# A change to a kernel

A Trainium2 kernel in raw Bass. Each change is traced through the code before it is run; then its result is given, and at the end why.

## The inputs

From the reference program:

~~~python
D_MODEL = 1024
BATCH = 1
SEQ = 256
DEPTH = 1
PLE_DIM = 256
MLA_HEADS = 8
MLA_NOPE_DIM = 64
MLA_ROPE_DIM = 32
MLA_V_DIM = 64
Q_LORA_RANK = 384
KV_LORA_RANK = 256
SB_HEADS = 8
SB_HEAD_DIM = 64
MLA_WIDTH = MLA_HEADS * MLA_V_DIM
SB_WIDTH = SB_HEADS * SB_HEAD_DIM
MIX_WIDTH = MLA_WIDTH + SB_WIDTH
IN_SPLITS = (Q_LORA_RANK,
             Q_LORA_RANK + KV_LORA_RANK,
             Q_LORA_RANK + KV_LORA_RANK + MLA_ROPE_DIM,
             Q_LORA_RANK + KV_LORA_RANK + MLA_ROPE_DIM + SB_WIDTH,
             Q_LORA_RANK + KV_LORA_RANK + MLA_ROPE_DIM + 2 * SB_WIDTH)
IN_COLS = Q_LORA_RANK + KV_LORA_RANK + MLA_ROPE_DIM + 3 * SB_WIDTH
ROPE_THETA = 10000.0
Q_BLOCK = 128
N_EXPERTS = 32
TOP_K = 4
D_FF = 1024
SWIGLU_LIMIT = 7.0
SWIGLU_ALPHA = 1.702
EXPERT_BLOCK = 128
RMS_EPS = 1e-6
MAX_POS_OFFSET = 4096
N_ATTN_HEADS = 8
HEAD_DIM = 64
D_ATTN = N_ATTN_HEADS * HEAD_DIM
MOBA_BLOCK = 256
MOBA_TOPK = 3
Q_CHUNK = 16
N_BUCKETS = 32
MAX_DISTANCE = 128
def setup_inputs(seed=0):
    out = dict(first_inputs(seed))
    for name, value in second_inputs(seed + 1).items():
        if name != "x":
            out[name + "_2"] = value
    return out
def setup_inputs(seed=0):
    import zlib
    import numpy as np
    out = dict(_drawn_inputs(seed))
    spreads = {}
    factors = {'b_gu': 8.0,
     'b_dn': 8.0,
     'g_ple': 6.768,
     'b_r_2': 23.438,
     'b_i_2': 8.0,
     'b_conv_ffn_2': 3.468}
    for name, (base, spread) in spreads.items():
        noise = np.random.default_rng([zlib.crc32(name.encode()), seed]).standard_normal(out[name].shape)
        drawn = base * np.exp(spread * noise) if base else spread * noise
        out[name] = __import__('jax').numpy.asarray(drawn.astype(out[name].dtype))
    for name, factor in factors.items():
        out[name] = (out[name] * factor).astype(out[name].dtype)
    return out
~~~

## The kernel

This version passes the check below. Parts that the changes do not touch are left out, as marked.

~~~python
import math
from contextlib import ExitStack
import numpy as np
import concourse.bass as bass
from concourse import mybir
F32 = mybir.dt.float32
F32R = mybir.dt.float32r
I32 = mybir.dt.int32
U32 = mybir.dt.uint32
ALU = mybir.AluOpType
ACT = mybir.ActivationFunctionType
AX = mybir.AxisListType
P = 128
T = 256
D = 1024
KD = D // P
NE = 32
CAP = 64
NSLOT = 8
SLOTW = 2048
NEG = -1.0e30
EPS = 1e-6
TWO_PI = 2.0 * math.pi
# ... lines 24 to 26 left out
MAGIC = 12582912.0
SBS = 64 ** -0.5
MLS = 96 ** -0.5
MORE = T // CAP - 1
MOST = 12
HIN = 14
OVX = 17
BDN = 5
EMB = 8
# ... lines 36 to 45 left out
def inv_freq_table():
    f = 10000.0 ** (-np.arange(0, 32, 2, dtype=np.float64) / 32)
    return f.astype(np.float32).reshape(1, 16)
class Events:
    def __init__(self, sem, **groups):
        self.sem, self.base, n = sem, {}, 0
        for name, k in groups.items():
            self.base[name] = n
            n += k
    def __getitem__(self, key):
        name, i = key
        return self.sem, self.base[name] + i + 1
class Steps:
    def __init__(self, sem):
        self.sem, self.n = sem, 0
    def up(self):
        self.n += 1
        return 1
    def now(self):
        return self.sem, self.n
class Banks:
    def __init__(self, full, out):
        self.full, self.out = full, out
        self.uses, self.next = [0] * 8, 0
    def take(self, b=None):
        if b is None:
            b = self.next
            self.next = (b + 1) % 8
        self.uses[b] += 1
        return b, self.uses[b] - 1
    def takes(self, n):
        return [self.take() for _ in range(n)]
    def out_before(self, use):
        return self.out[use[0]], use[1]
    def filled(self, use):
        return self.full[use[0]], use[1] + 1
    def emptied(self, use):
        return self.out[use[0]], use[1] + 1
def build_program(nc, I, out):
    ctx = ExitStack()
    with ctx:
        def sb(name, shape, dt=F32):
            return ctx.enter_context(nc.sbuf_tensor(name, shape, dt))
        def sem(name):
            return ctx.enter_context(nc.semaphore(name))
        def bc(ap, shape):
            return ap.broadcast_to(shape)
# ... lines 93 to 96 left out
        with nc.sbuf_tensor("W", [P, 2, 2, SLOTW], F32R) as W:
            pass
        W_rows = sb("W_rows", [P, 4 * SLOTW])
        with nc.sbuf_tensor("X", [P, 2, KD, T], F32R) as X:
            pass
        X_rows = sb("X_rows", [P, 2 * KD * T])
        one_hot = sb("one_hot", [P, 2, P], F32R)
# ... lines 104 to 110 left out
        ps = ctx.enter_context(nc.psum_tensor("ps", [P, 8, 512], F32))
        skew = nc.dram_tensor("skew", [8, 16, 512], F32, kind="Internal").ap()
# ... lines 113 to 119 left out
            return v
        def halves(buf):
            return (buf[:, 0:1024].rearrange("p (h k) -> p h k", h=8),
                    buf[:, 1024:3072].rearrange("p (h k) -> p h k", h=8))
        posi = sm[:, 318:320].bitcast(I32)
        invf, brt, iota = sm[:, 0:16], sm[:, 16:48], sm[:, 48:112]
        ss, rs = sm[:, 112:116], sm[:, 116:120]
        mx, rsum, onec, epsc = sm[:, 120:136], sm[:, 136:152], sm[:, 152:153], sm[:, 155:156]
        halfc = sm[:, 158:160]
        rqs, r0 = sm[:, 153:155], sm[:, 156:158]
        posm = sm[:, 160:224].rearrange("p (t e) -> p t e", t=2)
        gate = sm[:, 224:288].rearrange("p (t e) -> p t e", t=2)
        lam0, lam1, m1 = sm[:, 288:292], sm[:, 292:296], sm[:, 296:297]
        stage = ar(15360, 4, P)
        oht = ar(8192, 512)[0:33, :]
        rel = ar(8704, 16)[0:33, 0:8]
        qrow, krow = ar(0, 2, 768), ar(1536, 2, 768)
        qT, kT, vm = ar(3072, 8, T), ar(5120, 8, T), ar(7168, 2, 512)
        qsT, ksT, vs = ar(3072, 4, T), ar(4096, 4, T), ar(8192, 2, 512)
        SM, Z, L = ar(9216, 3072), ar(12288, 3072), ar(15360, 3072)
        prow = SM[:, 0:1344].rearrange("p (t n) -> p t n", t=2)
        rp = SM[:, 1344:1856].rearrange("p (a t h d) -> p a t h d", a=2, t=2, h=8)
        rk = SM[:, 1856:1984].rearrange("p (a t d) -> p a t d", a=4, t=2)
        cs = SM[:, 1984:2048].rearrange("p (a t d) -> p a t d", a=2, t=2)
        ang = SM[:, 2048:2080].rearrange("p (t d) -> p t d", t=2)
        ak = SM[:, 2080:2112].rearrange("p (t d) -> p t d", t=2)
        posf = SM[:, 2112:2114]
        R8 = u[0:8, 1, 512:1024]
        rsb1, dg1 = ar(5120, T), ar(5376, 2, P)
        PT, junk_a = ar(3072, 3072), ar(8192, 2, 512)
        sbh, mlh = u[:, :, 512:1024], u[:, :, 0:512]
        Z0, Z1 = halves(Z)
        L0, L1 = halves(L)
        S0, S1 = halves(SM)
        kh = krow.rearrange("p t (h d) -> p t h d", h=8)
        qh = qrow.rearrange("p t (h d) -> p t h d", h=8)
        vh = vm.rearrange("p t (h d) -> p t h d", h=8)
        Xf = X[:, :, :, :].rearrange("p a k t -> p (a k t)")
        Wf = W[:, :, :, :].rearrange("p a b n -> p (a b n)")
        Sr = [Xf[:, 512 * i:512 * i + 512].rearrange("p (t e s) -> p t e s", t=2, e=4) for i in range(2)]
        bgu2 = Xf[:, 1024:2048]
        yhi, ylo = ([Xf[:, 2048 + 1024 * j + 512 * i:2560 + 1024 * j + 512 * i] for i in range(2)] for j in range(2))
        S = [x.bitcast(F32) for x in Sr]
        junk_m = ar(2048, 1024)
        uhi, ulo = (Wf[:, 2048 * i:2048 * i + 2048].rearrange("p (t d) -> p t d", t=2) for i in range(2))
        GTr = [Wf[:, 6144 + 512 * i:6656 + 512 * i].rearrange("p (e t) -> p e t", e=2) for i in range(2)]
        Ex = [one_hot[:, i, :] for i in range(2)]
        Eoh, braw = ar(12192, 2, NE), ar(4096, 1024)
        xg = [ar(2048 + 2048 * i, KD, 4 * CAP) for i in range(2)]
        def by_rows(x):
            return x.rearrange("q (p i) -> q i p", i=4)
        glu, lin, sig, actv = (ar(6144 + 512 * i, 512) for i in range(4))
        uTp = ar(8192, 4, 512)
        actT = [ar(8192 + 512 * i, 4, P) for i in range(2)]
        yb = [ar(9216 + 512 * i, 512) for i in range(2)]
        lg, v8 = ar(10240, 2, NE), ar(10304, 2, 8)
        i8, f8, e8, z8 = ar(10320, 2, 8).bitcast(U32), ar(10336, 2, 8), ar(10352, 2, 4), ar(10360, 2)
        i32, tri, mk, oh = ar(10368, NE), ar(10400, P), ar(10528, 2, NE), ar(10592, 2, 4, NE)
        gT, gs, bdn = ar(10848, T), ar(11104, NE), ar(11136, D)
        Sg = msk[:, 0:2, :].rearrange("p t (e c s) -> p t e c s", e=2, c=2)
        over = posi[0:1, 0:1]
        bgo, xo, GTo = ar(12288, 2048), ar(14336, KD, CAP), ar(14848, T)
        So, Sgo = ar(15104, 2, CAP), ar(15232, 2, 2 * CAP)
        tb, gt, tt = (ar(15488 + 2 * MORE * NE * i, 2, MORE * NE) for i in range(3))
        wgu_o, wdn_o = ring[:, :, :], ring[:, 0:4, :].rearrange("p (c s) (k n) -> p c (s k) n", c=2, k=2)
        pp, prow2, pT, gfin = ar(0, 2, D), ar(9216, 2, 256), ar(9728, 2, T), ar(5120, 1024)
        Bb, PT3 = ar(0, 3072), ar(0, 3072)
        B0, B1 = halves(Bb)
        wbd = [ar(3072 + 512 * i, 4, P) for i in range(2)]
        S2 = ar(4096, 3072)
        T0, T1 = halves(S2)
        q2, k2 = ar(7168, 4, T), ar(8192, 4, T)
        rg, ig = ar(15360, 4, T), ar(16384, 4, T)
        rsb, dg = ar(17408, T), ar(17664, 2, P)
        gmix, gffn = ar(9216, 1024), ar(10240, 1024)
        v2 = ar(11264, 2, 512)
        xr, gr, xc = (ar(12288 + 1024 * i, 4, T) for i in range(3))
        junk = ar(15360, 2, D)
        uf = u[:, :, :].rearrange("p t d -> p (t d)")
        av, tv = (uf[:, 1024 * i:1024 * i + 1024].rearrange("p (c t) -> p c t", c=4) for i in range(2))
        o2 = junk[:, 0, :].rearrange("p (t d) -> p t d", t=2)
        fT = ar(0, 22, T)
        tmp = [ar(5632 + 256 * i, T) for i in range(8)]
        rows, used = {}, [0, 0, 0, 0]
        col0 = (0, 88, 176, 264)
        staged = []
        def vec(name, k):
            if name == "g_final":
                return I[name].rearrange("(k p) -> k p", p=P)
            return I[name].rearrange("a (k p) -> (a k) p", p=P)
        def stage_row(tile, name, src, n):
            rows[name] = (tile, used[tile])
            staged.append((tile, stage[used[tile]:used[tile] + n, tile, :], src))
            used[tile] += n
        stage_row(3, "g_attn", vec("g_attn", 8), 8)
        for name, k in (("g_cq", 3), ("g_ckv", 2), ("g_out_mla", 4), ("g_out_sb", 4), ("g_moe", 8),
                        ("g_ple", 8), ("g_pre_mix_2", 8), ("b_conv_lru_2", 4), ("b_r_2", 4), ("b_i_2", 4),
                        ("lam_2", 4), ("g_pre_ffn_2", 8), ("g_final", 8)):
            stage_row(0, name, vec(name, k), k)
        stage_row(0, "w_conv_lru_2", I["w_conv_lru_2"].rearrange("a j (k p) -> (a j k) p", p=P), 16)
        stage_row(1, "w_conv_ffn_2", I["w_conv_ffn_2"][0, 0:2].rearrange("j (k p) -> (j k) p", p=P), 88)
        stage_row(2, "w_conv_ffn_2b", I["w_conv_ffn_2"][0, 2:3].rearrange("j (k p) -> (j k) p", p=P), 44)
        stage_row(2, "b_conv_ffn_2", vec("b_conv_ffn_2", 44), 44)
        n_staged = [sum(t == tile for t, _, _ in staged) for tile in range(4)]
        def col(name, k=0):
            tile, r = rows[name]
            c = col0[tile] + r + k
            return cols[:, c:c + 1]
        places = [ring[:, i, :] for i in range(NSLOT)] + [ar(12288 + 2048 * i, 2048) for i in range(3)] + [ar(0, 2048)]
        places += [ar(4096, 2048), ar(6144, 2048), ar(8192, 2048), u[:, :, :].rearrange("p t d -> p (t d)")]
        members = {i: (i,) for i in range(len(places))}
        EARLY = (22, 23, 24)
        members.update({i: (i,) for i in EARLY})
        for i, v in enumerate([ring[:, 2 * j:2 * j + 2, :].rearrange("p a n -> p (a n)") for j in range(4)] + [ar(12288, 4096), ar(16384, 4096)]):
            members[len(places)] = (2 * i, 2 * i + 1) if i < 5 else (10, 15)
            places.append(v)
        places += [W_rows[:, 6144:8192], W_rows[:, 4096:6144], X_rows[:, 2048:4096]]
        PAIRS = [17, 20, 18, 21, 19, 16]
        loads, count, held = [], [0] * len(places), {}
        turn = {"order": list(range(NSLOT)), "at": 0}
        def take_turns(order):
            turn["order"], turn["at"] = order, 0
        def load(src, n_cols, place=None, **shape):
            i = place
            if place is None:
                i = turn["order"][turn["at"] % len(turn["order"])]
                turn["at"] += 1
            dst = places[i][:, 0:n_cols]
            if shape:
                dst = dst.rearrange("p (a b) -> p a b", **shape)
            count[i] += 1
            loads.append((dst, src, i, sorted({held[j] for j in members[i] if j in held}), count[i]))
            held.update({j: len(loads) - 1 for j in members[i]})
            return len(loads) - 1
        def slot(n, a=None):
            v = places[loads[n][2]]
            return v if a is None else v[:, 0:a[0] * a[1]].rearrange("p (a b) -> p a b", a=a[0])
        def kload(src, k0, nk, c0, nc_):
            return load(src[k0 * P:(k0 + nk) * P, c0:c0 + nc_].rearrange("(k p) n -> p k n", p=P), nk * nc_, a=nk)
        def cload(src, c0):
            return load(src[:, c0:c0 + 256].rearrange("(k p) n -> p k n", p=P), 2048, a=KD)
        w_in, w_o = I["w_in"][0], I["w_o"][0]
        L_qk = [cload(w_in, 672 + 256 * j) for j in range(4)]
        L_a = [kload(w_in, k, n, 0, 672) for k, n in ((0, 3), (3, 3), (6, 2))]
        L_v = [kload(w_in, 4 * j, 4, 1696, 512) for j in range(2)]
        L_uq = [kload(I["w_uq"][0], 0, 1, 0, 768), kload(I["w_uq"][0], 1, 2, 0, 768)]
        L_ukv = kload(I["w_ukv"][0], 0, 2, 0, 1024)
        L_o = {j: kload(w_o, 2 * j, 2, 0, 1024) for j in (2, 3, 0, 1)}
        L_gu, L_dn = {}, {}
        def gu_rows(x, m):
            c, i = m // 2, 2 * (m % 2)
            return I["w_gu"][0, x, 512 * c:512 * c + 512, :].rearrange("(p i) n -> p i n", i=4)[:, i:i + 2]
        def load_gu(x, k, place):
            L_gu.setdefault(x, {})[k] = load(gu_rows(x, k // 2)[:, k % 2], 2048, place=place)
        def load_gu_pair(x, m, place=None):
            n = load(gu_rows(x, m), 4096, place=place, a=2)
            L_gu.setdefault(x, {}).update({2 * m: n, 2 * m + 1: n})
        def dn_rows(x, c):
            return I["w_dn"][0, x, 512 * c:512 * c + 512, :].rearrange("(p i) n -> p i n", i=4)
        def load_dn_part(x, k, m, place=None):
            n = load(dn_rows(x, k // 4)[:, k % 4:k % 4 + m], 1024 * m, place=place, a=m)
            L_dn.setdefault(x, {}).update({k + i: (n, i, m) for i in range(m)})
        def load_dn(x):
            for k, m in [(0, 4), (4, 4)] if x < NE - 1 else [(0, 4), (4, 2), (6, 1), (7, 1)]:
                load_dn_part(x, k, m)
        load_gu_pair(0, 0, 16)
        load_gu_pair(0, 1, 17)
        load_gu_pair(1, 0, 20)
        load_dn_part(0, 0, 2, 11)
        load_gu_pair(1, 1, 18)
        load_gu(0, 4, 13)
        load_gu_pair(1, 2, 21)
        load_gu_pair(1, 3, 19)
        load_gu(0, 5, 12)
        load_gu(0, 6, 22)
        load_dn_part(0, 2, 2, 23)
        load_dn_part(0, 4, 2, 24)
        load_gu(0, 7, 14)
        load_dn_part(0, 6, 2, 0)
        take_turns(PAIRS)
        for x in range(2, NE):
            for m in range(KD // 2):
                load_gu_pair(x, m)
            load_dn(x - 1)
            if x == EMB:
                L_pp = load(I["w_ple_proj"][0].rearrange("(k p) n -> p k n", p=P), 2048, a=2)
        load_dn(NE - 1)
        first = turn["at"] % len(PAIRS)
        take_turns([i for j in PAIRS[first:] + PAIRS[:first] for i in members[j] if i < NSLOT])
        L_pg = [kload(I["w_ple_gate"][0], 4 * (j % 2), 4, 512 * (j // 2), 512) for j in range(4)]
        w2 = I["w_in_2"][0]
        L2_xr = [cload(w2, 1536 + 256 * j) for j in range(2)]
        L2_qk = [cload(w2, 256 * j) for j in range(4)]
        L2_gr = [cload(w2, 2048 + 256 * j) for j in range(2)]
        L2_v = [kload(w2, 4 * j, 4, 1024, 512) for j in range(2)]
        L2_o = [kload(I["w_out_2"][0], 2 * j, 2, 0, 1024) for j in (2, 3, 0, 1)]
        wup = I["w_up_2"][0]
        L2_up = [cload(wup, half * 2816 + i * 256) for i in range(11) for half in range(2)]
        L2_dn = [kload(I["w_down_2"][0], 2 * j, 2, 0, 1024) for j in range(11)]
        SPL = (L_qk + L_a + L_v + L_uq + [L_ukv] + [L_o[j] for j in (2, 3, 0, 1)] + L_pg + L2_xr + L2_qk + L2_gr + L2_v + L2_o
               + L2_up + L2_dn)
        order = {n: s for s, n in enumerate(SPL)}
        s_land = [sem(f"s_land{i}") for i in range(len(places))]
        BK = Banks([sem(f"s_full{b}") for b in range(8)], [sem(f"s_out{b}") for b in range(8)])
        full, taken = BK.full, BK.out
        s_stage = [sem(f"s_stage{i}") for i in range(4)]
        (s_x0, s_x1, s_pos, s_inv, s_brt, s_oht, s_rel, s_wr, s_skew, s_bgu, s_bdn, s_p, s_gfin, s_B, s_wbd, s_gmix,
         s_gffn, s_end0, s_end1) = (
            sem("d_" + n) for n in ("x0", "x1", "pos", "inv", "brt", "oht", "rel", "wr", "skew", "bgu", "bdn", "p", "gfin",
                                    "B", "wbd", "gmix", "gffn", "out0", "out1"))
        s_x = [s_x0, s_x1]
        s_first, s_hi0, s_lo0 = sem("s_first_half"), sem("s_first_hi"), sem("s_first_lo")
        s_scat = sem("s_scattered")
        act_own, dve_own = sem("s_act_own"), sem("s_dve_own")
        pool = Events(sem("s_pool"), zero=1, ident=1, mzero=2, msk=3, iota=1, one=1, tri=2, i32=1, ez=1, eoh=2, wz=1)
        squares = Events(sem("s_squares"), attn=2, c=4, sb=2, mla=2, moe=2, ple=2, fin=4, mix=4, ffn=2, end=4)
        means = Events(sem("s_means"), fin=1)
        s_half = Events(sem("s_half_means"), mix=2, end=2)
        roots = Events(sem("s_roots"), attn=1, c=2, sb=1, mla=1, moe=2, ple=1, fin=2, mix=2, ffn=2, end=2)
        s_kT = sem("s_k_scaled")
        normed = Events(sem("s_normed"), attn=1, c=1, sb=1, mla=1, gates=1, fin=1, ffn=1)
        x_hi = Events(sem("s_x_hi"), attn=4, c=3, sb=2, mla=2, ple=4, fin=2, fin2=2, lru=4, aT=2, ffn=4)
        s_hi, s_lo, s_pair = sem("s_w_hi"), sem("s_w_lo"), sem("s_w_pair")
        angle = Events(sem("s_angle"), sin=1, cos=1)
        wave = Events(sem("s_wave"), sin=1, cos=1)
        s_rel0, s_over = sem("s_rel_cleared"), sem("s_over")
        s_below, logs = sem("s_stick_minus_abs"), sem("s_stick_logs")
        sticks = sem("s_stick_sums")
        weights = sem("s_stick_weights")
        s_qr, s_kh = sem("s_q_roped"), sem("s_k_heads")
        s_hi10, s_lo10 = sem("s_uq_hi"), sem("s_uq_lo")
        shift1, shift2 = sem("s_shift1"), sem("s_shift2")
        exps1, exps2 = sem("s_exps1"), sem("s_exps2")
        hsum = Events(sem("s_h"), ple=4)
        s_y = sem("s_y")
        s_topd, s_tope = sem("s_top_shifted"), sem("s_top_exps")
        s_gate, s_gp, s_scale, s_uhi, s_ulo = sem("s_gates"), sem("d_gp"), sem("s_moe_scale"), sem("s_rows_hi"), sem("s_rows_lo")
        s_mk, s_sel, s_wg = sem("s_mask"), sem("s_sel"), sem("s_router_weights")
        s_uT = [sem("s_uT_dve"), sem("s_uT_act")]
        s_m1 = sem("s_most")
        s_used = sem("s_ring_used")
        s_glu, s_lin, s_sig, s_actv = sem("s_glu"), sem("s_lin"), sem("s_sig"), sem("s_actv")
        s_Sg = sem("s_sg")
        s_Ex = sem("s_one_hot")
        s_bhi, s_blo, s_yhi = sem("s_bias_hi"), sem("s_bias_lo"), sem("s_y_hi")
        s_lam = sem("s_lam_log")
        s_set, s_end = sem("s_set"), sem("s_end")
        o_p, o_a, o_v, o_d = (sem(f"s_o{n}") for n in "pavd")
        s_sigm, s_hple = sem("s_ple_gate"), sem("s_h_scaled")
        s_xc, s_log_a = sem("s_conv"), sem("s_log_a")
        s_ri, s_decay, s_tanh, s_root2, s_gelu = (sem("s_" + n) for n in ("r_i", "decay", "tanh", "root", "gelu"))
        s_var = sem("s_one_minus")
        lru = Events(sem("s_lru_pool"), ix=1, av2=1, it=1)
        s_xfree, s_r0, s_u0 = sem("s_x_free"), sem("s_ffn_root0"), sem("s_ffn_rows0")
        s_lru, s_lrul = sem("s_lru"), sem("s_lru_lo")
        s_o2 = sem("s_o2")
        s_conv, s_ggelu, s_f, s_fhi, s_flo, s_fused = (sem("s_" + n) for n in ("ffn_id", "ffn_gelu", "ffn", "f_hi", "f_lo", "f_used"))
        take, takes = BK.take, BK.takes
        U_c3 = take()
        U_xT = takes(4)
        U_qk = takes(2)
        U_rs = take()
        U_qk += takes(2)
        U_c = takes(3)
        U_a = [[take(5), None], [None, None]]
        U_z0, U_z1 = [take(6), take(7)], [[take(0), take(1)], [take(2), take(3)]]
        U_a[0][1], U_a[1] = take(4), [take(6), take(7)]
        U_rb = take(3)
        U_v = [take(0), take(1)]
        U_cT = [take(b) for b in (2, 4, 5)]
        U_uq = [[take(3), take(6)], [take(7), take(2)]]
        U_ukv = [[take(5), take(4)], [take(0), take(1)]]
        U_hq, U_hk = [take(b) for b in (3, 6, 7, 2)], [take(b) for b in (5, 4, 0, 1)]
        BK.next = 5
        U_m0, U_m1 = takes(2), takes(4)
        U_wl = takes(6)
        U_so = takes(2)
        U_wm = takes(6)
        U_mo = takes(2)
        U_sT = takes(2)
        U_o = [takes(2) for _ in range(2)]
        U_mT = takes(2)
        U_uT = [takes(2) for _ in range(2)]
        U_l = takes(2)
        U_pos = take()
        GB, LB, DB, TB = 4, 5, 6, 7
        U_gath = {(0, i): take(i) for i in range(4)}
        U_up, U_dn, U_turn, U_pT, U_gs = {}, {}, {}, {}, {}
        U_y, used_at = None, {}
        def plan_place(i):
            U_pT[i], U_gs[i] = take(TB), take(DB)
        def plan_down(x):
            U_dn[x] = take(DB)
        n_used = 0
        for x in range(NE):
            if x == 1 or x and x % 2 == 0:
# ... lines 416 to 435 left out
            if x == MOST:
                U_most = take(TB)
            if x in (2, 3):
                U_gath[1, 2 * x - 3] = take(TB)
            if 4 <= x < NE - 4:
                U_gath[x // 4 + 1, x % 4] = take(TB)
            U_turn[x] = take(TB)
            if x == EMB - 1:
                U_pp0 = take(TB)
            if x == EMB:
                U_pp = [[take(TB) for _ in range(2)] for _ in range(2)]
        plan_down(NE - 1)
        for j in range(4):
            n_used += j < 3
            for n, _, _ in (L_dn[NE - 1][2 * j + i] for i in range(2)):
                used_at[n] = (s_used, n_used) if j < 3 else BK.filled(U_dn[NE - 1])
        BK.next = 4
        U_hT = takes(4)
        U_pg = [[None, None], [None, None]]
        for n in range(2):
            for t in range(2):
                U_pg[t][n] = take()
        U_yT = takes(2)
        U_xr = takes(2)
        U_yT += takes(2)
        U_xr += takes(1)
        U_q2 = takes(1)
        U_rsb = take()
        U_q2 += takes(3)
        U_gr = takes(4)
        U_t0, U_t1 = takes(2), [takes(2) for _ in range(2)]
        U_gg = takes(2)
        U_v2 = takes(2)
        U_w2 = takes(6)
        U_o2 = takes(2)
        U_mix = [takes(2) for _ in range(2)]
        U_aT = takes(2)
        U_fT = [takes(2) for _ in range(2)]
        U_cv = takes(44)
        U_dd = [takes(2) for _ in range(2)]
        pair_free, n_pair = {}, 0
        ends = {6: U_a[1][1], 8: U_v[1], 10: U_uq[1][1], 11: U_ukv[1][1], 15: U_o[1][1], 17: U_pg[1][0], 19: U_pg[1][1], 29: U_v2[1], 33: U_mix[1][1]}
        ends.update({i: U_qk[i] for i in range(4)})
        ends.update({20 + i: U_xr[i + 1] for i in range(2)})
        ends.update({22 + i: U_q2[i] for i in range(4)})
        ends.update({26 + i: U_gg[i] for i in range(2)})
        ends.update({34 + i: U_cv[2 * i + 1] for i in range(22)})
        for s in range(56):
            if s in ends:
                pair_free[s] = BK.filled(ends[s])
            else:
                n_pair += 1
                pair_free[s] = (s_pair, n_pair)
        pair14 = pair_free[14]
        pair_free[14] = BK.filled(U_gath[NE // 4 - 1, 3])
        pair_free[15] = BK.filled(U_y[1][1])
        pair_free.update({56 + j: (s_fused, 2 * j + 2) for j in range(11)})
        def unloaded(n):
            if n in order:
                return lo_done(order[n])
            return BK.filled(U_pp[1][1]) if n == L_pp else used_at[n]
        def lo_done(s):
            return s_lo, s + 1
        def halved(s):
            n, b = SPL[s], s % 2
            w = loads[n][0]
            m = w.shape[1]
            return [W[:, b, j, 0:m * w.shape[2]].rearrange("p (a b) -> p a b", a=m) for j in range(2)]
        def pairs_of(x, a):
            return x.rearrange("p (r i) k -> p r i k", r=2)[:, :, 2 * a:2 * a + 2, :]
        def whole(use, n=512):
            return ps[:, use[0], 0:n]
        def in_two(use):
            return ps[:, use[0], :].rearrange("p (a b) -> p a b", a=2)
        def in_four(use):
            return ps[:, use[0], :].rearrange("p (a b) -> p a b", a=4)
        def h_o(t, n):
            return BK.emptied(U_o[t][n])
        def h_moe(t, n):
            return BK.emptied(U_y[t][n])
        parity = [4 * (hd % 2) + hd // 2 for hd in range(8)]
        block = ctx.enter_context(nc.Block())
        @block.sync
        def _(e):
            xv = I["x"][0].rearrange("(t p) d -> p t d", p=P)
            e.dma_start(h[:, 0, :], xv[:, 0, :]).then_inc(s_x[0], 16)
            e.dma_start(staged[0][1], staged[0][2]).then_inc(s_stage[3], 16)
            e.dma_start(h[:, 1, :], xv[:, 1, :]).then_inc(s_x[1], 16)
            for n, (dst, src, i, before, _) in enumerate(loads):
                if n == L_gu[OVX + 1][0]:
                    e.wait_ge(s_over, 1)
                    most = e.value_load(over, min_val=0, max_val=T)
                    with e.If(most >= CAP + 1):
                        e.wait_ge(*BK.filled(U_dn[OVX - 1]))
                        e.wait_ge(s_set, 1 + 2 * MORE)
                        with e.Fori(0, MORE * NE) as r:
                            e.dma_start(wgu_o.rearrange("p (c i) n -> p c i n", i=4), I["w_gu"][0, bass.ds(r % NE, 1), :, :].rearrange(
                                "a (c p i) n -> p (a c) i n", p=P, i=4)).then_inc(o_d, 16)
                            e.dma_start(bgo[0:1, :], I["b_gu"][0, bass.ds(r % NE, 1), :]).then_inc(o_d, 16)
                            e.wait_ge(o_p, r * 6 + 3)
                            e.dma_start(wdn_o, I["w_dn"][0, bass.ds(r % NE, 1), :, :].rearrange(
                                "a (c p i) n -> p (a c) i n", p=P, i=4)).then_inc(o_d, 16)
                            e.wait_ge(o_p, r * 6 + 6)
                            e.sem_inc(s_end, 1)
                for b in before:
                    e.wait_ge(*unloaded(b))
                if before:
                    pass
                elif i == 12:
                    e.wait_ge(s_blo, 2)
                elif i == 13:
                    e.wait_ge(*BK.filled(U_mo[1]))
                elif i == 14:
                    e.wait_ge(*BK.filled(U_l[1]))
                elif i == 21:
                    e.wait_ge(*BK.filled(U_mT[1]))
                elif i in EARLY:
                    e.wait_ge(*BK.filled(U_o[1][1]))
                elif i >= NSLOT:
                    e.wait_ge(*BK.filled(U_so[1]))
                if n == 0:
                    e.dma_start(dst[:, 0:4], src[:, 0:4]).then_inc(s_first, 16)
                    e.dma_start(dst[:, 4:8], src[:, 4:8]).then_inc(s_land[i], 16)
                    continue
                e.dma_start(dst, src).then_inc(s_land[i], 16)
            o = out[0].rearrange("(t p) d -> p t d", p=P)
            for t in range(2):
                for n in range(2):
                    c = slice(n * 512, (n + 1) * 512)
                    e.wait_ge(*BK.emptied(U_dd[t][n]))
                    e.dma_start(o[:, t, c], h[:, t, c]).then_inc((s_end0, s_end1)[t], 16)
            e.wait_ge(s_end0, 32)
            e.wait_ge(s_end1, 32)
        @block.gpsimd
        def _(e):
            e.memset(ident[:, :], 0.0).then_inc(pool.sem, 1)
            e.wait_ge(*pool["zero", 0])
            e.affine_select(out=ident[:, :], in_=ident[:, :], compare_op=ALU.not_equal, fill=1.0, base=0,
                            pattern=[[-1, P]], channel_multiplier=1).then_inc(pool.sem, 1)
            e.memset(msk[:, 0:2, :], 0.0).then_inc(pool.sem, 1)
            e.memset(msk[:, 2, :], -1.0).then_inc(pool.sem, 1)
            e.wait_ge(*pool["mzero", 1])
            for m, (op, fill) in enumerate(((ALU.is_ge, NEG), (ALU.is_gt, NEG), (ALU.is_gt, 0.0))):
                e.affine_select(out=msk[:, m, :], in_=msk[:, m, :], compare_op=op, fill=fill, base=P, pattern=[[-1, T]],
                                channel_multiplier=1).then_inc(pool.sem, 1)
            e.iota(iota, [[1, CAP]], base=1, channel_multiplier=0,
                   allow_small_or_imprecise_dtypes=True).then_inc(pool.sem, 1)
            e.memset(epsc, EPS)
            e.memset(onec, 1.0).then_inc(pool.sem, 1)
            for tile, dst, src in staged[1:]:
                if tile == 0:
                    e.dma_start(dst, src).then_inc(s_stage[0], 16)
            for t in range(2):
                e.dma_start(posi[:, t:t + 1],
                            I["positions"][0, t * P:(t + 1) * P].rearrange("(p a) -> p a", a=1)).then_inc(s_pos, 16)
            e.dma_start(invf, bc(I["c_inv_freq"], [P, 16])).then_inc(s_inv, 16)
            for tile, dst, src in staged[1:]:
                if tile:
                    e.dma_start(dst, src).then_inc(s_stage[tile], 16)
            e.dma_start(brt, bc(I["b_router"], [P, 32])).then_inc(s_brt, 16)
            e.dma_start(oht, I["c_bucket"]).then_inc(s_oht, 16)
            e.wait_ge(s_rel0, 1)
            e.dma_start(rel[0:32, :], I["rel_bias_2"]).then_inc(s_rel, 16)
            e.dma_start(wr[:, :, :], I["w_router"][0].rearrange("(k p) e -> p k e", p=P)).then_inc(s_wr, 16)
            e.wait_ge(*BK.emptied(U_rb))
            e.dma_start(skew, bc(R8.unsqueeze(1), [8, 16, 512])).then_inc(s_skew, 16)
            e.wait_ge(*BK.filled(U_mo[1]))
            for c in range(2):
                for part in range(2):
                    q = 64 * c + 32 * part
                    e.dma_start(braw[q:q + 32].rearrange("e (g n) -> e g n", g=2),
                                I["b_gu"][0].rearrange("e (g c n) -> e c g n", g=2, c=2)[:, c]).then_inc(s_bgu, 16)
            e.memset(tri, 1.0).then_inc(pool.sem, 1)
            e.wait_ge(*pool["tri", 0])
            e.affine_select(out=tri, in_=tri, compare_op=ALU.is_ge, fill=0.0, base=0, pattern=[[1, P]],
                            channel_multiplier=-1).then_inc(pool.sem, 1)
            e.iota(i32, [[1, NE]], base=0, channel_multiplier=0,
                   allow_small_or_imprecise_dtypes=True).then_inc(pool.sem, 1)
            e.memset(Eoh, 0.0).then_inc(pool.sem, 1)
            e.wait_ge(*pool["ez", 0])
            for part in range(2):
                if part:
                    e.wait_ge(*pool["eoh", 0])
                e.affine_select(out=Eoh, in_=Eoh, compare_op=ALU.not_equal, fill=1.0, base=-32 * part,
                                pattern=[[-64, 2], [-1, NE]], channel_multiplier=1).then_inc(pool.sem, 1)
            e.dma_start(gp.rearrange("p (c i) -> p c i", i=4),
                        I["g_moe"].rearrange("a (c p i) -> p (a c) i", p=P, i=4)).then_inc(s_gp, 16)
            e.dma_start(bdn[0:NE, :], I["b_dn"][0]).then_inc(s_bdn, 16)
            e.wait_ge(*pool["eoh", 1])
            e.wait_ge(*BK.filled(U_o[1][1]))
            for x in range(NE):
                if x >= 2:
                    e.wait_ge(*BK.filled(U_up[x - 2][1]))
                e.tensor_copy(Ex[x % 2].rearrange("p (c s) -> p c s", c=2),
                              bc(Eoh[:, :, x:x + 1], [P, 2, CAP])).then_inc(s_Ex, 1)
                if x == 2:
                    e.dma_start(prow2, I["p"][0, 0].rearrange("(t p) d -> p t d", p=P)).then_inc(s_p, 16)
            e.wait_ge(*BK.filled(U_dn[NE - 1]))
            e.dma_start(gfin, bc(I["g_final"].rearrange("(a d) -> a d", a=1), [P, D])).then_inc(s_gfin, 16)
            e.memset(ar(3072, 1024), 0.0).then_inc(pool.sem, 1)
            e.wait_ge(s_gfin, 16)
            for n in range(2):
                c = slice(n * 512, (n + 1) * 512)
                for t in range(2):
                    e.wait_ge(*hsum["ple", 2 * n + t])
                    e.tensor_tensor(u[:, t, c], h[:, t, c], gfin[:, c], ALU.mult).then_inc(s_y, 1)
                if n == 0:
                    e.wait_ge(*pool["wz", 0])
                    for i, name in enumerate(("w_r_2", "w_i_2")):
                        v = I[name][0].rearrange("(j s) c d -> s c j d", s=2)
                        for s2 in range(2):
                            e.dma_start(wbd[i][64 * s2:64 * s2 + 64, :, 64 * s2:64 * s2 + 64], v[s2]).then_inc(s_wbd, 16)
            e.wait_ge(s_skew, 16)
            for a in range(8):
                q = slice(16 * a, 16 * a + 16)
                e.dma_start(B0[q], bass.AP(skew.tensor, 255 - 16 * a, [[511, 16], [8192, 8], [1, P]])).then_inc(s_B, 16)
                e.dma_start(B1[q], bass.AP(skew.tensor, 127 - 16 * a, [[511, 16], [8192, 8], [1, T]])).then_inc(s_B, 16)
            e.dma_start(gmix, bc(I["g_post_mix_2"], [P, D])).then_inc(s_gmix, 16)
            e.dma_start(gffn, bc(I["g_post_ffn_2"], [P, D])).then_inc(s_gffn, 16)
            for x in U_gr[2:4]:
                e.wait_ge(*BK.emptied(x))
            e.wait_ge(s_xc, 4)
            e.tensor_tensor(ig, ig, xc, ALU.mult).then_inc(lru.sem, 1)
            e.wait_ge(s_decay, 1)
            e.wait_ge(s_tanh, 1)
            e.tensor_tensor(rg, av, av, ALU.mult).then_inc(lru.sem, 1)
            e.wait_ge(s_root2, 1)
            e.wait_ge(*lru["ix", 0])
            e.tensor_tensor(ig, ig, tv, ALU.mult).then_inc(lru.sem, 1)
        @block.scalar
        def _(e):
            own = Steps(act_own)
            primed = [300]
            def prime(f):
                e.activation(sm[:, primed[0]:primed[0] + 1], onec, f)
                primed[0] += 1
            def split(s):
                n = SPL[s]
                if s >= 2:
                    e.wait_ge(*pair_free[s - 2])
                e.wait_ge(s_land[loads[n][2]], 16 * loads[n][4])
                e.activation(halved(s)[0], loads[n][0], ACT.Copy).then_inc(s_hi, 1)
            def first_split(half):
                k = slice(4 * half, 4 * half + 4)
                e.wait_ge(*((s_first, 16) if half == 0 else (s_land[0], 16)))
                e.activation(halved(0)[0][:, k], loads[0][0][:, k], ACT.Copy).then_inc((s_hi0, s_hi)[half], 1)
            def parts(stage_, uses, hi, nk, gain, ks=None):
                for k in ks or range(0, nk, 2):
                    b = uses[k // 2][0]
                    e.wait_ge(*BK.filled(uses[k // 2]))
                    for j in range(min(2, nk - k)):
                        x = e.activation(hi[:, k + j, :], ps[:, b, j * T:(j + 1) * T], ACT.Copy, scale=gain(k + j))
                    x.then_inc(x_hi.sem, 1)
            def root(n, c, size, last, src=None, bias=epsc):
                e.wait_ge(*last)
                e.activation(rs[:, c:c + n], ss[:, c:c + n] if src is None else src, ACT.Sqrt, scale=1.0 / size,
                             bias=bias).then_inc(roots.sem, 1)
            def half_mean(name, t):
                e.wait_ge(*squares[name, 2 * t])
                e.activation(halfc[:, t:t + 1], ss[:, 2 * t:2 * t + 1], ACT.Identity, scale=1.0 / D,
                             bias=epsc).then_inc(s_half.sem, 1)
            def root_rows(name, t):
                e.wait_ge(*s_half[name, t])
                root(1, t, D, squares[name, 2 * t + 1], ss[:, 2 * t + 1:2 * t + 2], halfc[:, t:t + 1])
            e.wait_ge(*pool["one", 0])
            prime(ACT.Sqrt)
            e.wait_ge(*BK.emptied(U_c3))
            for half in range(2):
                parts("attn", U_xT, xin[0], KD, lambda k: col("g_attn", k), (4 * half,))
                first_split(half)
                parts("attn", U_xT, xin[0], KD, lambda k: col("g_attn", k), (4 * half + 2,))
            for t in range(2):
                e.wait_ge(s_x[t], 16)
                e.activation(u[:, t, :], h[:, t, :], ACT.Square, accum_out=ss[:, t:t + 1]).then_inc(squares.sem, 1)
                if t == 0:
                    split(1)
            root(2, 0, D, squares["attn", 1])
            def q_columns(i):
                e.wait_ge(*BK.filled(U_qk[i]))
                e.activation(qsT[:, 2 * i:2 * i + 2, :], in_two(U_qk[i]), ACT.Copy).then_inc(taken[U_qk[i][0]], 1)
            q_columns(0)
            split(2)
            q_columns(1)
            split(3)
            e.wait_ge(*angle["sin", 0])
            e.activation(cs[:, 1], ang, ACT.Sin).then_inc(wave.sem, 1)
            e.wait_ge(*angle["cos", 0])
            e.activation(cs[:, 0], ak, ACT.Sin).then_inc(wave.sem, 1)
            split(4)
            split(5)
            l_two = (L[:, 0:1024], L[:, 1024:3072])
            prime(ACT.Exp)
            marks = []
            for i in range(2):
                e.wait_ge(s_below, 1 + i)
                e.activation(l_two[i], l_two[i], ACT.Exp).then_inc(own.sem, own.up())
                marks.append(own.now())
                if i == 0:
                    split(6)
            prime(ACT.Ln)
            split(7)
            for i in range(2):
                e.wait_ge(*marks[i])
                e.activation(l_two[i], l_two[i], ACT.Ln, bias=1.0).then_inc(logs, 1)
            for t in range(2):
                e.wait_ge(*BK.filled(U_a[t][0]))
                e.activation(prow[:, t, 0:384], whole(U_a[t][0], 384), ACT.Copy,
                             scale=r0[:, t:t + 1]).then_inc(taken[U_a[t][0][0]], 1)
            split(8)
            for a, b_ in ((0, 384), (384, 640)):
                for t in range(2):
                    c = 2 * (a > 0) + t
                    e.wait_ge(*BK.emptied(U_a[t][a > 0]))
# ... lines 749 to 790 left out
            def weights_in(g):
                x = U_wl[g]
                e.wait_ge(*BK.filled(x))
                e.activation(Z[:, g * 512:(g + 1) * 512], whole(x), ACT.Copy).then_inc(taken[x[0]], 1)
# ... lines 795 to 826 left out
            def rows_hi(t, c):
                e.wait_ge(s_scale, t + 1)
                e.wait_ge(*pair14)
                e.activation(uhi[:, t, c].rearrange("q (i p) -> q i p", i=4), by_rows(h[:, t, c]), ACT.Copy,
                             scale=rs[:, t:t + 1]).then_inc(s_uhi, 1)
# ... lines 832 to 850 left out
            def turn(x):
                if x >= 2:
                    e.wait_ge(*BK.filled(U_dn[x - 2]))
                e.wait_ge(*BK.filled(U_turn[x]))
                e.activation(actT[x % 2], ps[:, TB, :].rearrange("p (j m) -> p j m", j=4),
                             ACT.Copy).then_inc(taken[TB], 1)
            def gates(x):
                e.wait_ge(s_glu, x + 1)
                e.activation(sig, glu, ACT.Sigmoid, scale=1.702).then_inc(s_sig, 1)
            def place(i):
                e.wait_ge(*BK.filled(U_pT[i]))
                if i >= 2:
                    e.wait_ge(s_scat, 2 * i - 2)
                e.activation(GTr[i % 2], in_two(U_pT[i]), ACT.Copy).then_inc(taken[TB], 1)
            def down(x):
                e.wait_ge(*BK.filled(U_dn[x]))
                if x >= 2:
                    e.wait_ge(s_scat, x - 1)
                e.wait_ge(*BK.emptied(U_gs[x // 2]))
                e.activation(yhi[x % 2], ps[:, DB, :], ACT.Copy, scale=gs[:, x:x + 1]).then_inc(s_yhi, 1)
# ... lines 871 to 941 left out
            def gate_half(n):
                for t in range(2):
                    e.wait_ge(*BK.filled(U_pg[t][n]))
                    e.activation(u[:, t, n * 512:(n + 1) * 512], whole(U_pg[t][n]), ACT.Sigmoid,
                                 scale=rs[:, t:t + 1]).then_inc(taken[U_pg[t][n][0]], 1)
# ... lines 947 to 986 left out
            def exps(c):
                e.wait_ge(shift2, 1 + c // 8)
                st = (T0, T1)[c // 8][:, c % 8, :]
                e.activation(st, st, ACT.Exp, bias=mx[:, c:c + 1], accum_out=rsum[:, c:c + 1]).then_inc(exps2, 1)
# ... lines 991 to 1020 left out
            def square_rows(name, t, uses):
                for n in range(2):
                    e.wait_ge(*BK.filled(uses[t][n]))
                    e.activation(junk[:, t, n * 512:(n + 1) * 512], whole(uses[t][n]), ACT.Square,
                                 accum_out=ss[:, 2 * t + n:2 * t + n + 1]).then_inc(squares.sem, 1)
                    if n == 0:
                        half_mean(name, t)
            def square_h(t):
                for n in range(2):
                    e.wait_ge(*BK.emptied(U_mix[t][n]))
                e.activation(u[:, t, :], h[:, t, :], ACT.Square, accum_out=ss[:, t:t + 1]).then_inc(squares.sem, 1)
# ... lines 1032 to 1091 left out
        def _(e):
            own = Steps(dve_own)
            def step(x):
                x.then_inc(own.sem, own.up())
            def split(s):
                hi, lo = halved(s)
                e.wait_ge(s_hi, s + 1)
                e.tensor_tensor(lo, loads[SPL[s]][0], hi.bitcast(F32), ALU.subtract).then_inc(s_lo, 1)
            def first_split(half):
                hi, lo = halved(0)
                k = slice(4 * half, 4 * half + 4)
                e.wait_ge((s_hi0, s_hi)[half], 1)
                e.tensor_tensor(lo[:, k], loads[0][0][:, k], hi[:, k].bitcast(F32),
                                ALU.subtract).then_inc((s_lo0, s_lo)[half], 1)
# ... lines 1106 to 1113 left out
            def over_root(name, i, c, n):
                e.wait_ge(*roots[name, i])
                step(e.reciprocal(rs[:, c:c + n], rs[:, c:c + n]))
                e.wait_ge(*own.now())
            def columns_in(tile, use, event):
                e.wait_ge(*BK.filled(use))
                n = used[tile]
                e.tensor_copy(cols[:, col0[tile]:col0[tile] + n], whole(use, n)).then_inc(taken[use[0]], 1)
# ... lines 1122 to 1188 left out
            def minus_abs(z, l_, uses):
                for x in uses:
                    e.wait_ge(*BK.emptied(x))
                e.scalar_tensor_tensor(out=l_, in0=z, scalar=-1.0, in1=z, op0=ALU.mult, op1=ALU.min).then_inc(s_below, 1)
# ... lines 1193 to 1210 left out
            def stick_parts(i):
                return ((Z[:, 0:1024], L[:, 0:1024], L0, P), (Z[:, 1024:3072], L[:, 1024:3072], L1, T))[i]
            def stick_above(i):
                z, l_, lh, n = stick_parts(i)
                e.wait_ge(logs, i + 1)
                step(e.scalar_tensor_tensor(out=l_, in0=z, scalar=0.0, in1=l_, op0=ALU.max, op1=ALU.add))
                return own.now()
# ... lines 1218 to 1224 left out
            def stick_end(i, ready):
                z, l_, lh, n = stick_parts(i)
                e.wait_ge(*ready)
                e.tensor_tensor(l_, l_, z, ALU.add).then_inc(sticks, 1)
            def stick_end_pairs(a, ready):
                e.wait_ge(*ready)
                e.tensor_tensor(pairs_of(L1, a), pairs_of(L1, a), pairs_of(Z1, a), ALU.add).then_inc(sticks, 1)
# ... lines 1232 to 1272 left out
            def heads_in(dst, uses, i):
                e.wait_ge(*BK.filled(uses[i]))
                e.tensor_copy(dst[0:96, 2 * i:2 * i + 2, :], in_two(uses[i])[0:96]).then_inc(taken[uses[i][0]], 1)
# ... lines 1276 to 1303 left out
            def weights_in(g):
                e.wait_ge(*BK.filled(U_wm[g]))
                e.tensor_copy(PT[:, g * 512:(g + 1) * 512], whole(U_wm[g])).then_inc(taken[U_wm[g][0]], 1)
# ... lines 1307 to 1339 left out
            def add_o(t, n):
                x = U_o[t][n]
                hs = h[:, t, n * 512:(n + 1) * 512]
                e.wait_ge(*BK.filled(x))
                e.tensor_tensor(hs, hs, whole(x), ALU.add).then_inc(taken[x[0]], 1)
            def turned_out(t):
                x = U_uT[t][1]
                e.wait_ge(*BK.filled(x))
                e.tensor_copy(uTp[:, 2 * t + 1, :], whole(x)).then_inc(taken[x[0]], 1)
            def scaled(t):
                e.wait_ge(*roots["moe", t])
                e.reciprocal(rs[:, t:t + 1], rs[:, t:t + 1]).then_inc(s_scale, 1)
                e.wait_ge(s_scale, t + 1)
            def rows_lo(t, c, n):
                e.wait_ge(s_uhi, n)
                e.scalar_tensor_tensor(out=ulo[:, t, c].rearrange("q (i p) -> q i p", i=4), in0=by_rows(h[:, t, c]),
                                       scalar=rs[:, t:t + 1], in1=uhi[:, t, c].bitcast(F32).rearrange("q (i p) -> q i p", i=4),
                                       op0=ALU.mult, op1=ALU.subtract).then_inc(s_ulo, 1)
# ... lines 1358 to 1403 left out
            def select(j):
                c = slice(4 * j, 4 * j + 4)
                if j >= 2:
                    e.wait_ge(*BK.filled(U_gath[j - 2, 3]))
                e.tensor_tensor(Sr[j % 2], bc(iota.unsqueeze(1).unsqueeze(1), [P, 2, 4, CAP]),
                                bc(posm[:, :, c].unsqueeze(3), [P, 2, 4, CAP]), ALU.is_equal).then_inc(s_sel, 1)
# ... lines 1410 to 1434 left out
            def gates_of(i):
                e.wait_ge(*BK.filled(U_gs[i]))
                e.tensor_copy(gs[:, 2 * i:2 * i + 2], ps[:, DB, 0:2]).then_inc(taken[DB], 1)
            def down(x):
                e.wait_ge(s_yhi, x + 1)
                e.scalar_tensor_tensor(out=ylo[x % 2], in0=ps[:, DB, :], scalar=gs[:, x:x + 1], in1=yhi[x % 2].bitcast(F32), op0=ALU.mult,
                                       op1=ALU.subtract).then_inc(taken[DB], 1)
# ... lines 1442 to 1556 left out
            def scaled(dst, i, use, done):
                e.wait_ge(*BK.filled(use))
                e.tensor_tensor(dst[:, 2 * i:2 * i + 2, :], in_two(use), bc(rsb.unsqueeze(1), [P, 2, T]),
                                ALU.mult).then_inc(done, 1)
# ... lines 1561 to 1621 left out
            def gelu_in(i):
                e.wait_ge(*BK.filled(U_gg[i]))
                for j in range(2):
                    y = e.tensor_tensor(gr[:, 2 * i + j, :], ps[:, U_gg[i][0], j * T:(j + 1) * T], rsb, ALU.mult)
                y.then_inc(taken[U_gg[i][0]], 1)
# ... lines 1627 to 1663 left out
            def gained(name, t, n, uses, gb):
                c = slice(n * 512, (n + 1) * 512)
                e.wait_ge(*squares[name, 2 * t + n])
                step(e.tensor_tensor(u[:, t, c], whole(uses[t][n]), gb[:, c], ALU.mult))
            def gained_rows(name, t, uses, gb):
                for n in range(2):
                    gained(name, t, n, uses, gb)
            def add_rows(t, n, uses):
                x = uses[t][n]
                c = slice(n * 512, (n + 1) * 512)
                e.scalar_tensor_tensor(out=h[:, t, c], in0=u[:, t, c], scalar=rs[:, t:t + 1], in1=h[:, t, c], op0=ALU.mult,
                                       op1=ALU.add).then_inc(taken[x[0]], 1)
# ... lines 1676 to 1705 left out
            def inner(k):
                e.wait_ge(s_fhi, k + 1)
                e.tensor_tensor(X[:, 1, k % 8, :], fT[:, k, :], X[:, 0, k % 8, :].bitcast(F32),
                                ALU.subtract).then_inc(s_flo, 1)
# ... lines 1710 to 1744 left out
        def _(e):
            def claim(use):
                if use[1]:
                    e.wait_ge(*BK.out_before(use))
            def mm3(o, x, w, start, stop, wide):
                pairs = ((x[0], w[0]), (x[0], w[1]), (x[1], w[0])) if wide else ((w[0], x[0]), (w[0], x[1]), (w[1], x[0]))
                for i, (l, r) in enumerate(pairs):
                    y = e.matmul(o, l, r, start=start and i == 0, stop=stop and i == 2)
                return y
# ... lines 1754 to 1839 left out
            def two_columns(s, use):
                e.wait_ge(*lo_done(s))
                claim(use)
                for m in range(2):
                    y = columns_in(s, m, ps[:, use[0], m * T:(m + 1) * T])
                y.then_inc(full[use[0]], 1)
# ... lines 1846 to 1848 left out
            def x_turned(t, i):
                for j in range(2):
                    k = 2 * i + j
                    y = e.transpose(ps[:, U_xT[i][0], j * T + t * P:j * T + (t + 1) * P], h[:, t, k * P:(k + 1) * P],
                                    ident[:, :])
                return y
# ... lines 1855 to 2023 left out
            def sticks_turned():
                e.wait_ge(*normed["sb", 0])
                for i in range(2):
                    turned(U_sT[i], sbh, 2 * i, 2)
            weigh_values(PT, vm, U_mo, U_wm, sticks_turned)
            sT_ready = lambda k: BK.emptied(U_sT[k // 2 - 2])
            mT_ready = lambda k: BK.emptied(U_mT[k // 2])
            rows_in(12, (4, 5), 0, U_o, xin, 4, 3, 512, 1024, sT_ready).then_inc(s_pair, 1)
            e.wait_ge(*normed["mla", 0])
            for i in range(2):
                turned(U_mT[i], mlh, 2 * i, 2)
            rows_in(13, (6, 7), 0, U_o, xin, 4, 3, 512, 1024, sT_ready).then_inc(s_pair, 1)
            for t, n in ((0, 0), (0, 1), (1, 0)):
                rows_part(14, (0, 1), t, n, U_o, mT_ready, False)
            for t, n in ((0, 0), (0, 1), (1, 0)):
                rows_part(15, (2, 3), t, n, U_o, mT_ready, True)
            def turned_rows(t, half):
                x = U_uT[t][half]
# ... lines 2042 to 2048 left out
            turned_rows(0, 1)
            rows_part(14, (0, 1), 1, 1, U_o, mT_ready, False).then_inc(s_pair, 1)
            rows_part(15, (2, 3), 1, 1, U_o, mT_ready, True)
            def bias(x):
                e.wait_ge(s_Ex, x + 1)
                for half, use in enumerate(U_up[x]):
                    claim(use)
                    e.matmul(ps[:, use[0], :], Ex[x % 2], bgu2[:, half * 512:half * 512 + 512],
                             start=True, stop=False)
# ... lines 2058 to 2126 left out
            def turn(x):
                claim(U_turn[x])
                e.wait_ge(s_actv, x + 1)
                for j in range(4):
                    y = e.transpose(ps[:, TB, j * P:(j + 1) * P], actv[:, j * P:(j + 1) * P], ident[:, :])
                y.then_inc(full[TB], 1)
# ... lines 2133 to 2388 left out
_INS = ['x', 'p', 'positions', 'w_in', 'g_attn', 'g_cq', 'w_uq', 'g_ckv', 'w_ukv', 'g_out_mla', 'g_out_sb', 'w_o', 'g_moe',
# ... lines 2390 to 2393 left out
def kernel(**inputs):
# ... lines 2395 to 2401 left out
    for name, a in given.items():
        arrays[f"in_{name}_dram"] = a
        aps[name] = nc.dram_tensor(f"in_{name}_dram", a.shape, mybir.dt.from_np(a.dtype), kind="ExternalInput").ap()
    out = nc.dram_tensor("out_0_dram", (1, T, D), F32, kind="ExternalOutput").ap()
# ... lines 2406 to 2409 left out
~~~

## The check

Each version is built for the chip and then run in the instruction-level simulator with its race detector on. The run must end, and the outputs must be finite and agree with the reference within bounds. A version can fail by a data race, a semaphore race, a deadlock, NaN or inf, wrong values, a read of memory that it has not written, or a refusal by the build. The simulator fills memory that was never written with NaN and refuses most reads of bytes that still belong to an earlier tile.

## Change 1, to the kernel above

~~~diff
--- before.py
+++ after.py
@@ -550,7 +550,7 @@
                 elif i == 21:
                     e.wait_ge(*BK.filled(U_mT[1]))
                 elif i in EARLY:
-                    e.wait_ge(*BK.filled(U_o[1][1]))
+                    pass
                 elif i >= NSLOT:
                     e.wait_ge(*BK.filled(U_so[1]))
                 if n == 0:
@@ -622,7 +622,7 @@
                         I["g_moe"].rearrange("a (c p i) -> p (a c) i", p=P, i=4)).then_inc(s_gp, 16)
             e.dma_start(bdn[0:NE, :], I["b_dn"][0]).then_inc(s_bdn, 16)
             e.wait_ge(*pool["eoh", 1])
-            e.wait_ge(*BK.filled(U_o[1][1]))
+            pass
             for x in range(NE):
                 if x >= 2:
                     e.wait_ge(*BK.filled(U_up[x - 2][1]))
~~~

### Trace

1. Hunks in order.
 - Hunk 1, sync queue: loads with `i in EARLY`, places 22, 23 and 24, lose `e.wait_ge(*BK.filled(U_o[1][1]))`. Places touched: `W_rows[:, 6144:8192]`, `W_rows[:, 4096:6144]`, `X_rows[:, 2048:4096]`.
 - Hunk 2, gpsimd: the same wait goes before the loop that writes `Ex[x % 2]`. Touches `one_hot`, `Eoh`, `s_Ex`.

2. What are places 22 to 24? `W` is opened and closed by `with ...: pass`, then `W_rows` of equal size is allocated, so they share addresses; `X` and `X_rows` do too. `W` is [P,2,2,2048], hence flat columns 4096:6144 are `W[:,1,0]` and 6144:8192 are `W[:,1,1]`. `X` is [P,2,8,256], so columns 2048:4096 are `X[:,1]`, the low halves of all eight chunks.

3. Who last uses `W[:,1]` before these loads? `halved(s)` takes `b = s % 2`, `j` 0 for high and 1 for low. `SPL` has 4+3+2+2+1 = 12 entries before `L_o`, so the `L_o` splits are s = 12 to 15. Split 15 (odd) fills `W[:,1,0]` through scalar and `W[:,1,1]` through vector. Each is `m * w.shape[2]` = 2*1024 = 2048 columns, so places 23 and 22 are covered completely.

4. Who reads split 15? The tensor engine: `rows_part(15, (2, 3), t, n, U_o, mT_ready, True)` for (0,0), (0,1), (1,0), and then, after `turned_rows(0, 1)` and the (1,1) part of 14, `rows_part(15, (2, 3), 1, 1, U_o, mT_ready, True)`. The body of `rows_part` is left out, but `ends` has `15: U_o[1][1]`: the release of pair 15 is the fill of that bank. The removed wait is exactly this event.

5. Do the loads carry another wait? `before` comes from `held` over `members[i]`. For 22, 23, 24, `members` is `(i,)`, and these are their first loads, so `before` is empty. With `pass` as the branch body, the final `elif i >= NSLOT` is not reached either. Each DMA is issued with no wait of its own.

6. Does the earlier part of the sync queue supply the order? Loads run in list order: 16, 17, 20, 11, 18, 13, 21, 19, 12, then 22, 23, 24, then 14.
 - Place 19 has members 6 and 7, held by loads 14 and 15; `lo_done(15)` is `s_lo >= 16`. That says vector has finished writing the low half of split 15, not that the matmuls have read it.
 - Place 21 waits for `U_mT[1]`, a transpose issued before split 15's matmuls.
 - Place 13 waits for `U_mo[1]`, earlier still.
 - Place 12 waits for `s_blo >= 2`, considered next.
 - Place 14 waits for `U_l[1]`, but its load comes after the three.

7. Could `s_blo >= 2` imply that `U_o[1][1]` is full? The bias split reads `braw` and writes `bgu2 = Xf[:, 1024:2048]`, which is `X[:,0,4:8]`. Those chunks serve splits 12 and 13, through `(4, 5)` and `(6, 7)`; their release comes before splits 14 and 15. Nothing in those operands depends on bank `U_o[1][1]`. The lines that issue the increments are left out; if vector issued them after `add_o(1, 1)`, an order would follow by queue. No printed line shows that, so this order stays unestablished.

8. And place 24? It overwrites `X[:,1]`, whose chunks 0 to 3 hold the low halves of the turned MLA rows; the (0,1) and (2,3) arguments of 14 and 15 name those chunks. The same last reader and the same missing event apply. The bytes loaded are expert 0's down-projection rows, so an early landing would also corrupt the attention output. On SBUF ports the Trainium skill says DMA and engine sides are physically separate, so no port arbitration delays the write.

9. Hunk 2: does Pool now write too early? `one_hot` is its own tensor, outside `W` and `X`. `Eoh` is complete by the kept `pool["eoh", 1]`. For x = 0 and 1 nothing earlier printed reads `Ex`; x = 2 waits `U_up[0][1]`, x = 31 waits `U_up[29][1]`. Tensor's `bias(0)` still follows split 15 on its own queue. The `prow2` DMA comes after x = 2's wait. This removal is closed by the kept waits.

10. Is there a deadlock or count shift? Only waits went, no increments; `s_land[22..24]` still reach 16 and `s_Ex` counts the same. No cycle appears.

11. Weighing: the Pool change is harmless. The sync change lets DMA writes into `W[:,1]` and `X[:,1]` run with only `s_lo >= 16` and `s_blo >= 2` behind them, while the (1,1) matmuls of split 15 still read those bytes. The only way out is an unprinted placement of the bias split. The forecast is a data race, with wrong output sums as its later effect.

Verdict before the run: it fails with a data race (chance of passing: 22 in 100).

### Result

The version failed with a data race.

~~~text
RaceCondition: Single-core race (core 0)
WRITE(W_rows) without proper synchronization with prior op READ(W) which is PE instruction #685, but this WRITE is only synchronized with PE instructions through #653. The current op is SDMA packets on HWDGE queue of SP (qSPDynamicHW) engines 0,1,2,3,4,5,6,7,8,9,10,11,12,13,14,15 (#29 on engine 0).
Prior Instruction I-4739 :  PE Matmult out=[dt.float32@ps_set+3584:[[4096, 128], [1, 512]]] in=[dt.float32r@W_set+6144:[[8192, 128], [1, 512]], dt.float32r@X_set+640:[[4096, 128], [1, 128]]] start_tensor_calc=False stop_tensor_calc=False tile_size=(128, 128) tile_position=(0, 0) 
Current Instruction I-102 :  SP DMACopy out=[dt.float32@W_rows_set+6144:[[8192, 128], [1, 2048]]] in=[dt.float32@in_w_gu_dram_set+1052672:[[8192, 128], [1, 2048]]] queue=qSPDynamicHW mode=Copy oob_is_err=True cce_op=AluOpType.bypass single_packet=False ant_dge_precooked=True  update:S[s_land22]+=16
~~~

## Trying a fix

Steps 3 to 6 found this. The write `W_rows_set+6144` is place 22, `load_gu(0, 6, 22)`; the read `W_set+6144` with `X_set+640` is a split 15 low-half matmul, PE #685. The DMA is ordered only through PE #653. The EARLY branch must again wait for `BK.filled(U_o[1][1])`; the Pool line can stay out.

~~~diff
--- before.py
+++ after.py
@@ -551,5 +551,5 @@
                     e.wait_ge(*BK.filled(U_mT[1]))
                 elif i in EARLY:
-                    pass
+                    e.wait_ge(*BK.filled(U_o[1][1]))
                 elif i >= NSLOT:
                     e.wait_ge(*BK.filled(U_so[1]))
~~~

The fill of `U_o[1][1]` follows the last matmul of split 15, so all three EARLY loads come after the reads of `W[:, 1]` and `X[:, 1]`. The Pool removal stays: `one_hot` has its own bytes, `Eoh` is guarded by `pool["eoh", 1]`, and later turns wait for `U_up`. The remaining risk is that `one_hot` or `Eoh` shares bytes or a semaphore with a left-out line that the first fault hid. No count changes. Chance of passing: 85 in 100.

The patched version passed the check.

The run confirms that the restored wait in the sync queue is enough, and that the kernel passes with the Pool wait removed; the patched version was not run on a chip. The patch cures the fault. It gives up the half of the change that let the three `EARLY` loads be issued before split 15's last matmul, and it keeps the Pool half. No run tests the bytes of places 23 and 24 alone.

## Why change 1 failed

The deciding rule is in the code and in the race report: a DMA that reuses bytes which another engine reads must be ordered, by its own wait or by an earlier one on its queue, after every such read of the old bytes has completed, and the wait for the write that filled them does not stand in for it. Before the change, `BK.filled(U_o[1][1])` on the sync queue gave that order, because that bank is filled by the last `rows_part(15, ...)`.

A chip can be harmed: the Trainium skill's SBUF page says that engine and DMA ports are separate, so no port contention holds the DMA back, and weights could be overwritten before they are read.

The trace in hindsight. The forecast before the run was right. Steps 3 to 6 decided it.

Step 11 is false in "with only `s_lo >= 16` and `s_blo >= 2` behind them": the queue had also passed `U_so[1]`, `U_mo[1]` and `U_mT[1]`, as step 6 partly lists. None covers split 15's matmuls.

The pair reported is in the (1,0) part, in bank 7, which by the `takes` calls is `U_o[1][0]`. Step 11 names the (1,1) part, which is equally unordered by the code.

Step 4 is inexact in "the release of pair 15 is the fill of that bank": a later line overwrites `pair_free[15]` with `BK.filled(U_y[1][1])`. The entry in `ends` still names the bank of the last `rows_part(15, ...)`, so the conclusion stands.

Step 7 left `s_blo` open on left-out lines; the message settles it, since no wait covered the reported read. Step 9's reading of the Pool removal is borne out by the patched version, which keeps it and passes. The message does not name place 24's race in step 8; the restored wait covers it and place 23.

To carry over. When a wait is removed before a DMA that reuses bytes, under the same name or another, find each engine's last read of the old bytes and check that the remaining waits order the DMA after those reads have completed, not merely after the write that filled the bytes.
